# A change to a kernel

A Trainium2 kernel in Tile for eight cores. Each change is traced through the code before it is run; then its result is given, and at the end why.

## The inputs

From the reference program:

~~~python
D_MODEL = 1024
BATCH = 1
SEQ = 2048
DEPTH = 1
CHUNK = 64
SB_BLOCK = 128
EPS = 1e-6
DN_HEADS = 4
DN_DK = 128
DN_DV = 128
DN_CONV = 4
SB_HEADS = 8
SB_DH = 64
DN_WIDTH = DN_HEADS * DN_DV
SB_WIDTH = SB_HEADS * SB_DH
N_BRANCH = 2
A_QKV1 = 2 * DN_HEADS * DN_DK + DN_WIDTH
A_Z1 = A_QKV1 + DN_WIDTH
A_B1 = A_Z1 + DN_HEADS
A_A1 = A_B1 + DN_HEADS
B_QKV1 = A_A1 + 3 * SB_WIDTH
B_Z1 = B_QKV1 + SB_WIDTH
G1 = B_Z1 + N_BRANCH * D_MODEL
PROJ_WIDTH = G1
kernel_name = 'hybrid_deltanet_stickbreaking_gated_merge'
_drawn_inputs = setup_float32
def setup_float32(seed: int = 0) -> dict:
    key = jax.random.key(0)
    ks = jax.random.split(key, 14)
    f32 = jnp.float32
    nl = DEPTH
    nrm = jax.random.normal
    x = nrm(ks[0], (BATCH, SEQ, D_MODEL), f32)
    norm_gain = 1.0 + 0.02 * nrm(ks[1], (nl, D_MODEL), f32)
    w_in = nrm(ks[2], (nl, D_MODEL, PROJ_WIDTH), f32) * D_MODEL ** -0.5
    b_gate = 0.02 * nrm(ks[3], (nl, N_BRANCH * D_MODEL), f32)
    conv_w = nrm(ks[4], (nl, DN_CONV, A_QKV1), f32) * DN_CONV ** -0.5
    a_log = jnp.log(jax.random.uniform(ks[5], (nl, DN_HEADS), f32, minval=1.0, maxval=16.0))
    dt = jnp.exp(jax.random.uniform(ks[6], (nl, DN_HEADS), f32,
                                    minval=math.log(1e-3), maxval=math.log(1e-1)))
    dt_bias = dt + jnp.log(-jnp.expm1(-dt))
    dn_out_gain = 1.0 + 0.02 * nrm(ks[7], (nl, DN_DV), f32)
    sb_q_gain = 1.0 + 0.02 * nrm(ks[8], (nl, SB_DH), f32)
    sb_k_gain = 1.0 + 0.02 * nrm(ks[9], (nl, SB_DH), f32)
    w_up_a = nrm(ks[10], (nl, DN_WIDTH, D_MODEL), f32) * DN_WIDTH ** -0.5
    w_up_b = nrm(ks[11], (nl, SB_WIDTH, D_MODEL), f32) * SB_WIDTH ** -0.5
    w_out = nrm(ks[12], (nl, D_MODEL, D_MODEL), f32) * D_MODEL ** -0.5
    return {'x': x, 'norm_gain': norm_gain, 'w_in': w_in, 'b_gate': b_gate, 'conv_w': conv_w,
            'a_log': a_log, 'dt_bias': dt_bias, 'dn_out_gain': dn_out_gain,
            'sb_q_gain': sb_q_gain, 'sb_k_gain': sb_k_gain, 'w_up_a': w_up_a,
            'w_up_b': w_up_b, 'w_out': w_out}
def setup_float32(seed=0):
    import zlib
    import numpy as np
    out = dict(_drawn_inputs(seed))
    spreads = {}
    factors = {'norm_gain': 4.413,
     'b_gate': 8.0,
     'a_log': 2.764,
     'dn_out_gain': 8.0,
     'sb_q_gain': 8.0,
     'sb_k_gain': 8.0}
    for name, (base, spread) in spreads.items():
        noise = np.random.default_rng([zlib.crc32(name.encode()), seed]).standard_normal(out[name].shape)
        drawn = base * np.exp(spread * noise) if base else spread * noise
        out[name] = __import__('jax').numpy.asarray(drawn.astype(out[name].dtype))
    for name, factor in factors.items():
        out[name] = (out[name] * factor).astype(out[name].dtype)
    return out
def setup_inputs():
    return {k: jnp.asarray(v).astype(jnp.bfloat16) for k, v in setup_float32(0).items()}
~~~

## The kernel

This version passes the check below. Parts that the changes do not touch are left out, as marked.

~~~python
import numpy as np
import ml_dtypes
import concourse.bass as bass
from concourse import mybir
BF = mybir.dt.bfloat16
F32 = mybir.dt.float32
A = mybir.ActivationFunctionType
OP = mybir.AluOpType
AX = mybir.AxisListType
GROUPS = [list(range(8))]
S, D = 2048, 1024
NT = 8
CB = 2056
CG = 4104
def input_shard_spec():
    return {"x": (None, ("core_a", "core_b", "hbm"), None)}
def _constants():
    i = np.arange(128)
    r, c = i[:, None], i[None, :]
    cols = {}
    cols["ident"] = (r == c)
    cols["suf"] = (r >= c)
# ... lines 23 to 41 left out
def kernel(tc, ins, outs):
    nc = tc.nc
    PSUM = bass.MemoryType.PSUM
    x, w_in = ins["x"], ins["w_in"]
    out = outs[0]
    pid = nc.partition_id()
    hd = pid // 2
# ... lines 49 to 54 left out
    with contextlib.ExitStack() as es:
        P = es.enter_context(tc.tile_pool(name="big", bufs=1))
        W = es.enter_context(tc.tile_pool(name="work", bufs=2))
        PG = es.enter_context(tc.tile_pool(name="pg", bufs=3, space=PSUM))
        PB = es.enter_context(tc.tile_pool(name="pb", bufs=2, space=PSUM))
        PA = es.enter_context(tc.tile_pool(name="pa", bufs=2, space=PSUM))
        PT = es.enter_context(tc.tile_pool(name="pt", bufs=1, space=PSUM))
        early = contextlib.ExitStack()
        E = early.enter_context(tc.tile_pool(name="early", bufs=1))
        late = []
        EARLY = {"u", "wgT", "wgR", "wsT", "wsR", "dg", "prm", "tbb", "sqn", "actqk", "kbt", "dec", "qn"}
        LATE = {"rb", "oas", "wfin"}
        def t1(shape, dt, name):
            pool = E if name in EARLY else late[0] if name in LATE else P
            return pool.tile(shape, dt, name=name)
        def g3():
            return PG.tile([128, 4, 128], F32, name="g3", tag="pg")
        xs = t1([128, 2, D], BF, "xs")
# ... lines 73 to 76 left out
        C = {k: cbt[:, o:o + n] for k, (o, n) in off.items()}
        ident = C["ident"]
        W2 = w_in[0]
        def wcols(start, n):
            return W2[:, bass.ds(start, n)].rearrange("(k p) c -> p k c", p=128)
        ng8 = t1([8, 128], BF, "ng8")
# ... lines 83 to 85 left out
        sf = t1([128, 1], F32, "sf")
# ... lines 87 to 106 left out
        man = contextlib.ExitStack()
        man.enter_context(tc.manual_schedule(engines={mybir.EngineType.Activation}))
# ... lines 109 to 112 left out
        mh = t1([128, 4], F32, "mh")
        nc.vector.memset(mh[:], -0.5)
        xT = [t1([128, 8, 128], BF, "xT%d" % t) for t in range(2)]
        xn = E.tile([128, 2, D], BF, name="xn", tag="e4")
# ... lines 117 to 119 left out
        ppn = PA.tile([128, 8], BF, name="ppn", tag="pa")
# ... lines 121 to 123 left out
        for t in range(2):
# ... lines 125 to 128 left out
            pt = PG.tile([128, 8, 128], BF, name="ptr", tag="pg")
# ... lines 130 to 132 left out
        xa = [P.tile([128, 8, 8, 128], BF, name="xa%d" % t, tag="xa%d" % t) for t in range(2)]
        with tc.collective(replica_groups=GROUPS, shared_outs=[xa[0][:], xa[1][:]], sems=2) as cc:
            incs = [cc.remote_dma_broadcast_einops(xa[t][:], xT[t][:], remote_sem=cc.sems[t], repeat="R p k f -> S p R k f") for t in range(2)]
            for t in range(2):
                cc.wait_inc(cc.sems[t], incs[t], acquire=[xa[t][:]])
        ppf = PA.tile([128, 128], BF, name="ppf", tag="pa")
        nc.tensor.transpose(ppf[:], prm[:], ident)
        nc.vector.tensor_copy(pf[:, 8:37], ppf[:, 8:37])
        def held(dst, src):
            one = dst
            while len(one.shape) > 2:
                one = one[:, 0]
            nc.gpsimd.tensor_copy(one[0:1, 0:1], xa[0][0:1, 0, 0, 0:1])
            nc.sync.dma_start(dst, src)
# ... lines 147 to 155 left out
        wgc = [P.tile([128, 8, 512], BF, name="wg%d" % c, tag="wg%d" % c) for c in range(4)]
# ... lines 157 to 164 left out
        for p in range(2):
            for b in range(3):
# ... lines 167 to 170 left out
                if p:
                    ph = PA.tile([128, 4], F32, name="ph", tag="pa")
# ... lines 173 to 178 left out
        cva = E.tile([128, 1024], F32, name="cva", tag="e4")
# ... lines 180 to 195 left out
        def norm(b, n):
            dst, on = ((qn, "o128"), (kn, "ones"))[b]
            sl = slice(512 * n, 512 * n + 512)
            pn = g3()
            nc.tensor.matmul(pn[:].rearrange("p a f -> p (a f)"), C[on], sqn[:, b, sl], start=True, stop=True)
            rr = W.tile([128, 512], F32, name="rr")
            nc.scalar.activation(rr[:], pn[:].rearrange("p a f -> p (a f)"), A.Ln, bias=epx[:, b:b + 1])
            nc.scalar.activation(rr[:], rr[:], A.Exp, scale=-0.5)
            nc.vector.tensor_tensor(dst[:, sl], actqk[:, b, sl], rr[:], OP.mult)
        norm(1, 0)
        norm(1, 1)
        zg = t1([128, NT, 128], BF, "zg")
        ba = t1([128, NT, 2], F32, "ba")
        for t0, n in ((0, 3), (3, 3), (6, 2)):
            pz = PB.tile([128, 3, 136], F32, name="pz", tag="pb")
            for j in range(n):
                t = t0 + j
                for k in range(8):
                    nc.tensor.matmul(pz[:, j, :], xa[t % 2][:, bass.ds(s4 + t // 2, 1), k, :].rearrange("p o f -> p (o f)"), wgR[:, k, :], start=(k == 0), stop=(k == 7))
            nc.vector.tensor_copy(ba[:, t0:t0 + n, 0:1], pz[:, 0:n, bass.ds(128 + hd, 1)])
            nc.vector.tensor_copy(ba[:, t0:t0 + n, 1:2], pz[:, 0:n, bass.ds(132 + hd, 1)])
            nc.vector.tensor_copy(zg[:, t0:t0 + n, :], pz[:, 0:n, 0:128])
        albf = t1([128, 2], F32, "albf")
        nc.vector.tensor_copy(albf[:], alb[:])
        negA = t1([128, 1], F32, "negA")
# ... lines 221 to 223 left out
        gx = t1([128, 2, NT], F32, "gx")
        beta = t1([128, NT], F32, "beta")
        nc.vector.tensor_scalar(gx[:, 0, :], ba[:, :, 1], albf[:, 1:2], None, OP.add)
        nc.vector.tensor_scalar_mul(gx[:, 1, :], gx[:, 0, :], -1.0)
        nc.vector.tensor_tensor(gx[:, 1, :], gx[:, 0, :], gx[:, 1, :], OP.min)
        nc.scalar.activation(gx[:, 1, :], gx[:, 1, :], A.Exp)
        nc.scalar.activation(gx[:, 1, :], gx[:, 1, :], A.Ln, bias=1.0)
        nc.vector.scalar_tensor_tensor(gg[:], gx[:, 0, :], 0.0, gx[:, 1, :], OP.max, OP.add)
        nc.vector.tensor_scalar_mul(gg[:], gg[:], negA[:, 0:1])
# ... lines 233 to 235 left out
        pgc = PA.tile([128, 3, NT], F32, name="pgc", tag="pa")
# ... lines 237 to 243 left out
        bge = t1([128, NT], F32, "bge")
        nc.vector.tensor_tensor(bge[:], beta[:], egs[:, 0, :], OP.mult)
        tgf = E.tile([128, NT, 128], F32, name="tgf", tag="e4")
        tbb = t1([128, NT, 128], BF, "tbb")
        b8 = [128, NT, 128]
        nc.vector.tensor_tensor(tgf[:], triF.unsqueeze(1).to_broadcast(b8), gg[:].unsqueeze(2).to_broadcast(b8), OP.mult)
        nc.vector.tensor_tensor(tbb[:], ident.unsqueeze(1).to_broadcast(b8), beta[:].unsqueeze(2).to_broadcast(b8), OP.mult)
        egl = []
        dec = t1([128, NT, 128], BF, "dec")
        qd = t1([128, 1024], BF, "qd")
        kbt = t1([128, 1024], BF, "kbt")
        for n in range(2):
            sl = slice(512 * n, 512 * n + 512)
            pg = g3()
            nc.tensor.matmul(pg[:], onesF, tgf[:, 4 * n:4 * n + 4, :], start=True, stop=True)
            pb = g3()
            nc.tensor.matmul(pb[:], C["ones"], tbb[:, 4 * n:4 * n + 4, :], start=True, stop=True)
            nc.vector.tensor_tensor(kbt[:, sl], kn[:, sl], pb[:].rearrange("p a b -> p (a b)"), OP.mult)
            dm = W.tile([128, 4, 128], F32, name="dm", bufs=1)
            for j in range(4):
                t = 4 * n + j
                nc.vector.scalar_tensor_tensor(dm[:, j, :], pg[:, j, :], ngc[:, t:t + 1], C["neg"], OP.add, OP.add)
            nc.scalar.activation(dec[:, 4 * n:4 * n + 4, :], dm[:], A.Exp)
            eg = W.tile([128, 512], BF, name="eg")
            nc.scalar.activation(eg[:], pg[:].rearrange("p a b -> p (a b)"), A.Exp)
            egl.append(eg)
        MT = t1([128, NT, 128], BF, "MT")
        QK = t1([128, NT, 128], BF, "QK")
        Xc = P.tile([128, NT, 128], BF, name="Xc", tag="Xc")
        Yc = t1([128, NT, 128], BF, "Yc")
        def bc(m):
            return m.unsqueeze(1).to_broadcast([128, 4, 128])
        for n in range(2):
            tl = slice(4 * n, 4 * n + 4)
            pk = g3()
            for j in range(4):
                sl = slice(128 * (4 * n + j), 128 * (4 * n + j) + 128)
                nc.tensor.matmul(pk[:, j, :], kn[:, sl], kbt[:, sl], start=True, stop=True)
            nc.vector.tensor_tensor(MT[:, tl, :], pk[:], dec[:, tl, :], OP.mult)
            c0 = W.tile([128, 4, 128], BF, name="cl%d" % n, bufs=3)
            nc.vector.tensor_tensor(c0[:], MT[:, tl, :], bc(C["m0"]), OP.mult)
            nc.vector.tensor_tensor(Yc[:, tl, :], bc(ident), c0[:], OP.subtract)
            px = PA.tile([128, 4, 128], BF, name="px", tag="pa")
            for j in range(4):
                nc.tensor.transpose(px[:, j, :], Yc[:, 4 * n + j, :], ident)
            nc.scalar.copy(Xc[:, tl, :], px[:])
        def qpart(n):
            tl = slice(4 * n, 4 * n + 4)
            norm(0, n)
            pq = g3()
            for j in range(4):
                sl = slice(128 * (4 * n + j), 128 * (4 * n + j) + 128)
                nc.tensor.matmul(pq[:, j, :], kn[:, sl], qn[:, sl], start=True, stop=True)
            nc.vector.tensor_tensor(QK[:, tl, :], pq[:], dec[:, tl, :], OP.mult)
            sl = slice(512 * n, 512 * n + 512)
            nc.gpsimd.tensor_tensor(qd[:, sl], qn[:, sl], egl[n][:], OP.mult)
        vz = t1([128, 16, 128], BF, "vz")
        def vproj(t0):
            pv = PB.tile([128, 4, 128], F32, name="pv", tag="pb")
            for j in range(4):
                t = t0 + j
                for k in range(8):
                    nc.tensor.matmul(pv[:, j, :], xa[t % 2][:, t // 2, k, :], wsR[:, k, :], start=(k == 0), stop=(k == 7))
            nc.vector.tensor_copy(vz[:, t0:t0 + 4, :], pv[:])
        qk = P.tile([128, S], BF, name="qk", tag="qk")
        kT = P.tile([64, S], BF, name="kT", tag="kT")
# ... lines 310 to 315 left out
        def qkproj(h, p):
            pq = PB.tile([128, 4, 128], F32, name="pq", tag="pb")
            for k in range(8):
                nc.tensor.matmul(pq[:], wsT[:, k, :], xa[p][:, 4 * h:4 * h + 4, k, :], start=(k == 0), stop=(k == 7))
            qr = qrs[h, p] = W.tile([128, 4, 128], F32, name="qr", bufs=4)
            nc.vector.tensor_copy(qr[:], pq[:])
        def qknorm(h, p):
            qr = qrs[h, p]
            sq = W.tile([128, 4, 128], BF, name="sqb")
            nc.scalar.activation(sq[:], qr[:], A.Square)
            pn = PA.tile([128, 4, 128], F32, name="pn", tag="pa")
            nc.tensor.matmul(pn[:], C["bd"], sq[:], start=True, stop=True)
            rr = W.tile([128, 4, 128], F32, name="rr")
            nc.scalar.activation(rr[:], pn[:], A.Ln, bias=epx[:, 1:2])
            nc.scalar.activation(rr[:], rr[:], A.Exp, scale=-0.5)
            dst = qkv[:, 4 * h:4 * h + 4, p, :]
            nc.vector.scalar_tensor_tensor(dst, qr[:], qks[:, 0:1], rr[:], OP.mult, OP.mult)
            nc.sync.dma_start(ktv[:, 4 * h:4 * h + 4, p, :], dst[64:128])
        vp = t1([128, 16, 64], BF, "vp")
        def shifted(ps, h, stop):
            v8 = vz[:, 8 * h:8 * h + 8, 0:64]
            nc.tensor.matmul(ps[:], C["sh"], v8, start=True, stop=False)
            lo = 1 if h == 0 else 0
            nc.tensor.matmul(ps[:, lo:8, :], C["sh0"], vz[:, 8 * h + lo - 1:8 * h + 7, 0:64], start=False, stop=stop)
        def diffs(h):
            pd = PB.tile([128, 8, 64], F32, name="pd", tag="pb")
            shifted(pd, h, True)
            nc.vector.tensor_tensor(vp[:, 8 * h:8 * h + 8, :], pd[:], vz[:, 8 * h:8 * h + 8, 0:64], OP.subtract)
        b4 = [128, 4, 128]
        def level(n, l):
            tl = slice(4 * n, 4 * n + 4)
            cl = W.tile(b4, BF, name="cl%d" % n, bufs=3)
            (nc.vector if l < 3 else nc.gpsimd).tensor_tensor(cl[:], MT[:, tl, :], bc(C["m%d" % l]), OP.mult)
            pT = g3()
            for j in range(4):
                nc.tensor.matmul(pT[:, j, :], cl[:, j, :], Xc[:, 4 * n + j, :], start=True, stop=True)
            IT = W.tile(b4, BF, name="IT%d" % n)
            nc.vector.tensor_tensor(IT[:], bc(ident), pT[:], OP.subtract)
            if l < 6:
                pX = g3()
                for j in range(4):
                    nc.tensor.matmul(pX[:, j, :], Yc[:, 4 * n + j, :], IT[:, j, :], start=True, stop=True)
            pY = g3()
            for j in range(4):
                nc.tensor.matmul(pY[:, j, :], IT[:, j, :], Yc[:, 4 * n + j, :], start=True, stop=True)
            if l < 6:
                nc.scalar.copy(Xc[:, tl, :], pX[:])
            nc.scalar.copy(Yc[:, tl, :], pY[:])
        def rows(n):
            tl = slice(4 * n, 4 * n + 4)
            pt = PA.tile([128, 4, 256], BF, name="ptk", tag="pa")
            for j in range(4):
                t = 4 * n + j
                sl = slice(128 * t, 128 * t + 128)
                nc.tensor.transpose(pt[:, j, 0:128], kn[:, sl], ident)
                nc.tensor.transpose(pt[:, j, 128:256], actv[:, sl], ident)
            nc.vector.tensor_tensor(kg[:, tl, 0:128], pt[:, :, 0:128], bge[:, tl].unsqueeze(2).to_broadcast(b4), OP.mult)
            nc.vector.tensor_tensor(kg[:, tl, 128:256], pt[:, :, 128:256], beta[:, tl].unsqueeze(2).to_broadcast(b4), OP.mult)
            nc.vector.tensor_tensor(kd[:, tl, :], pt[:, :, 0:128], egs[:, 2, tl].unsqueeze(2).to_broadcast(b4), OP.mult)
        def solve(n):
            tl = slice(4 * n, 4 * n + 4)
            for t in (4 * n, 4 * n + 2):
                pw = PG.tile([128, 2, 256], F32, name="pw", tag="pg")
                for j in range(2):
                    nc.tensor.matmul(pw[:, j, :], Yc[:, t + j, :], kg[:, t + j, :], start=True, stop=True)
                nc.scalar.copy(wu[:, t:t + 2, :], pw[:])
            p1 = g3()
            for j in range(4):
                nc.tensor.matmul(p1[:, j, :], wu[:, 4 * n + j, 0:128], kd[:, 4 * n + j, :], start=True, stop=True)
            for j in range(4):
                t = 4 * n + j
                nc.vector.scalar_tensor_tensor(AT[:, t, :], ident, egs[:, 1, t:t + 1], p1[:, j, :], OP.mult, OP.subtract)
            p2 = g3()
            for j in range(4):
                nc.tensor.matmul(p2[:, j, :], kd[:, 4 * n + j, :], wu[:, 4 * n + j, 128:256], start=True, stop=True)
            nc.scalar.copy(Bm[:, tl, :], p2[:])
        def wtr(n):
            tl = slice(4 * n, 4 * n + 4)
            p3 = g3()
            for j in range(4):
                nc.tensor.matmul(p3[:, j, :], kg[:, 4 * n + j, 0:128], Yc[:, 4 * n + j, :], start=True, stop=True)
            nc.scalar.copy(wT[:, tl, :], p3[:])
        def chain(St, first, ts):
            for t in ts:
                if first and t == 0:
                    nc.vector.tensor_copy(St[:, 1, :], Bm[:, 0, :])
                    continue
                if not first and t == NT - 1:
                    break
                pS = PA.tile([128, 128], F32, name="pS", tag="pa")
                nc.tensor.matmul(pS[:], AT[:, t, :], St[:, t, :], start=True, stop=True)
                nc.vector.tensor_tensor(St[:, t + 1, :], pS[:], Bm[:, t, :], OP.add)
        oacc = t1([128, 16, 64], F32, "oacc")
        def sb_z(k0):
            pz = PB.tile([128, 2, 256], F32, name="psz", tag="pb")
            for j in range(2):
                kb = k0 + j
                w = 256 if kb < 15 else 128
                nc.tensor.matmul(pz[:, j, 0:w], kT[:, 128 * kb:128 * kb + 128], qk[0:64, 128 * kb:128 * kb + w], start=True, stop=True)
            if k0 < 14:
                nc.scalar.activation(sp[:, k0:k0 + 2, :], pz[:], A.Softplus)
            else:
                nc.scalar.activation(sp[:, 14, :], pz[:, 0, :], A.Softplus)
                nc.scalar.activation(sp[:, 15, 0:128], pz[:, 1, 0:128], A.Softplus)
            k2 = C["kltq"].unsqueeze(1).to_broadcast([128, 2, 128])
            nc.gpsimd.tensor_tensor(sp[:, k0:k0 + 2, 0:128], sp[:, k0:k0 + 2, 0:128], k2, OP.mult)
        def sb_f(k0):
            pe = PB.tile([128, 2, 256], F32, name="pe", tag="pb")
            if k0 < 14:
                nc.tensor.matmul(pe[:], C["suf"], sp[:, k0:k0 + 2, :], start=True, stop=False)
                nc.tensor.matmul(pe[:, :, 128:256], C["ones"], sp[:, k0 + 1:k0 + 3, 0:128], start=False, stop=True)
                nc.scalar.activation(Fm[:, k0:k0 + 2, :], pe[:], A.Exp, scale=-1.0)
            else:
                nc.tensor.matmul(pe[:, 0, :], C["suf"], sp[:, 14, :], start=True, stop=False)
                nc.tensor.matmul(pe[:, 0, 128:256], C["ones"], sp[:, 15, 0:128], start=False, stop=True)
                nc.tensor.matmul(pe[:, 1, 0:128], C["suf"], sp[:, 15, 0:128], start=True, stop=True)
                nc.scalar.activation(Fm[:, 14, :], pe[:, 0, :], A.Exp, scale=-1.0)
                nc.scalar.activation(Fm[:, 15, 0:128], pe[:, 1, 0:128], A.Exp, scale=-1.0)
            k2 = C["kltq"].unsqueeze(1).to_broadcast([128, 2, 128])
            nc.vector.tensor_tensor(Fm[:, k0:k0 + 2, 0:128], Fm[:, k0:k0 + 2, 0:128], k2, OP.mult)
        def sb_av(h):
            po = PB.tile([128, 8, 64], F32, name="po", tag="pb")
            shifted(po, h, False)
            for j in range(8):
                b = 8 * h + j
                if b:
                    nc.tensor.matmul(po[:, j, :], Fm[:, b - 1, 128:256], vp[:, b - 1, :], start=False, stop=False)
                nc.tensor.matmul(po[:, j, :], Fm[:, b, 0:128], vp[:, b, :], start=False, stop=(j == 7))
            nc.vector.tensor_copy(oacc[:, 8 * h:8 * h + 8, :], po[:])
        gt = t1([128, 16, 256], BF, "gt")
        hbg = t1([128, 17], F32, "hbg")
        pgt = PT.tile([128, 2, 256], F32, name="pgt")
        def gate(m):
            pg = pgt[:, m % 2, :]
            for t in range(2):
                for k in range(8):
                    nc.tensor.matmul(pg[:, 128 * t:128 * t + 128], wgc[m // 4][:, k, 128 * (m % 4):128 * (m % 4) + 128], xT[t][:, k, :], start=(k == 0), stop=(k == 7))
            nc.scalar.activation(gt[:, m, :], pg, A.Tanh, bias=hbg[:, m:m + 1], scale=0.5)
        qkproj(0, 0)
        qkproj(0, 1)
        level(0, 1)
        level(1, 1)
        qkproj(1, 0)
        qkproj(1, 1)
        qknorm(0, 0)
        qknorm(0, 1)
        level(0, 2)
        level(1, 2)
        qknorm(1, 0)
        qknorm(1, 1)
        level(0, 3)
        level(1, 3)
        for t0 in range(0, 16, 4):
            vproj(t0)
        qpart(0)
        qpart(1)
        diffs(0)
        diffs(1)
        early.close()
        late.append(es.enter_context(tc.tile_pool(name="late", bufs=1, reuse_waits="tile")))
        wfin = t1([128, 16, D], BF, "wfin")
        wua, wub, wo = wfin[:, 0:4, :], wfin[:, 4:8, :], wfin[:, 8:16, :]
        for w, nm in ((wub, "w_up_b"), (wua, "w_up_a"), (wo, "w_out")):
            nc.sync.dma_start(w, ins[nm][0].rearrange("(k p) c -> p k c", p=128))
        x1 = P.tile([128, 8, 1024], BF, name="x1", tag="xa1")
        kg = x1[:, 0:2, :].rearrange("p a (t f) -> p (a t) f", f=256)
        wu = x1[:, 2:4, :].rearrange("p a (t f) -> p (a t) f", f=256)
        kd, wT, AT, Bm = (x1[:, i, :].rearrange("p (t f) -> p t f", f=128) for i in range(4, 8))
        spF = P.tile([128, 2, 16, 256], BF, name="spF", tag="xa0")
        sp, Fm = spF[:, 0], spF[:, 1]
        rows(0)
        rows(1)
        sb_z(0)
        sb_z(2)
        level(0, 4)
        level(1, 4)
        sb_z(4)
        sb_z(6)
        sb_z(8)
        level(0, 5)
        level(1, 5)
        sb_z(10)
        sb_z(12)
        sb_z(14)
        man.close()
        nc.vector.tensor_copy(hbg[0:1, :], sp[0:1, 15, 0:17])
        nc.vector.tensor_scalar_mul(hbg[:, 0:16], bgf, 0.5)
        nc.vector.memset(hbg[:, 16:17], 0.0)
        level(0, 6)
        level(1, 6)
        for k0 in range(0, 16, 2):
            sb_f(k0)
        S1 = t1([128, NT + 1, 128], BF, "S1")
        solve(0)
        chain(S1, True, range(0, 4))
        solve(1)
        chain(S1, True, range(4, 8))
        wtr(0)
        wtr(1)
        Sg = t1([128, 8, 128], BF, "Sg")
        with tc.collective(replica_groups=GROUPS, shared_outs=[Sg[:]], sems=1) as cc:
            (recv,) = cc.sems
            inc = cc.remote_dma_broadcast_einops(Sg[:], S1[:, NT, :], remote_sem=recv, repeat="R p f -> S p R f")
            cc.wait_inc(recv, inc, acquire=[Sg[:]])
        sb_av(0)
        sb_av(1)
        zh = P.tile([128, 2, 16, 64], BF, name="zh", tag="Yz")
        zt, zu = zh[:, 0], zh[:, 1]
        nc.scalar.activation(zu, vz[:, :, 64:128], A.Tanh, scale=0.5, bias=hbg[:, 16:17])
        nc.vector.scalar_tensor_tensor(zt, zu, 1.0, vz[:, :, 64:128], OP.add, OP.mult)
        th = zh[:, 1].rearrange("p (t a) f -> p t (a f)", a=2)
        nc.scalar.activation(th, zg[:], A.Tanh, scale=0.5, bias=hbg[:, 16:17])
        nc.vector.scalar_tensor_tensor(zg[:], th, 1.0, zg[:], OP.add, OP.mult)
        nc.gpsimd.tensor_tensor(zg[:], zg[:], dng[:].unsqueeze(1).to_broadcast([128, NT, 128]), OP.mult)
        fm = t1([1, 1], F32, "fm")
        fi = t1([1, 1], mybir.dt.int32, "fi")
        nc.vector.tensor_reduce(fm[:], Fm[0:1, 1:15, 128:256], AX.XY, OP.max)
        nc.vector.tensor_scalar(fi[:], fm[:], 0.0, None, OP.is_gt)
        for m in range(8, 16):
            gate(m)
        ET = mybir.EngineType
        flag = nc.values_load(fi[0:1, 0:1], engines=[ET.PE, ET.Activation, ET.DVE], min_val=0, max_val=1)
        sFx = P.tile([128, 2, 16, 128], BF, name="sFx", tag="wg2")
        spx, Fx = sFx[:, 0], sFx[:, 1]
        with tc.If(flag > 0):
            for b in range(2, 16):
                for k0 in range(0, b - 1, 4):
                    n = min(4, b - 1 - k0)
                    pz = PB.tile([128, 4, 128], F32, name="pfz", tag="pb")
                    for j in range(n):
                        nc.tensor.matmul(pz[:, j, :], kT[:, 128 * (k0 + j):128 * (k0 + j) + 128], qk[0:64, 128 * b:128 * b + 128], start=True, stop=True)
                    nc.scalar.activation(spx[:, k0:k0 + n, :], pz[:, 0:n, :], A.Softplus)
                for k0 in range(0, b - 1, 4):
                    n = min(4, b - 1 - k0)
                    pe = PB.tile([128, 4, 128], F32, name="pfe", tag="pb")
                    nc.tensor.matmul(pe[:, 0:n, :], C["suf"], spx[:, k0:k0 + n, :], start=True, stop=True)
                    nc.scalar.activation(Fx[:, k0:k0 + n, :], pe[:, 0:n, :], A.Exp, scale=-1.0)
                pcar = PA.tile([128, 16], F32, name="pcar", tag="pa")
                for kb in range(b + 1):
                    st = spx[:, kb, :] if kb < b - 1 else sp[:, b - 1, 128:256] if kb == b - 1 else sp[:, b, 0:128]
                    nc.tensor.matmul(pcar[:], st, C["step"][:, 16 - kb:32 - kb], start=(kb == 0), stop=(kb == b))
                ce = W.tile([128, 16], F32, name="ce")
                nc.scalar.activation(ce[:], pcar[:], A.Exp, scale=-1.0)
                for k0 in range(0, b - 1, 8):
                    n = min(8, b - 1 - k0)
                    po = PB.tile([128, 8, 64], F32, name="pfo", tag="pb")
                    for j in range(n):
                        nc.tensor.matmul(po[:, j, :], Fx[:, k0 + j, :], vp[:, k0 + j, :], start=True, stop=True)
                    ow = W.tile([128, 8, 64], F32, name="ow", bufs=1)
                    nc.vector.tensor_tensor(ow[:, 0:n, :], po[:, 0:n, :], ce[:, k0:k0 + n].unsqueeze(2).to_broadcast([128, n, 64]), OP.mult)
                    orow = W.tile([128, 64], F32, name="orow", bufs=1)
                    nc.vector.tensor_reduce(orow[:], ow[:, 0:n, :].rearrange("p k d -> p d k"), AX.X, OP.add)
                    nc.vector.tensor_tensor(oacc[:, b, :], oacc[:, b, :], orow[:], OP.add)
        ob = P.tile([128, 16, 64], BF, name="ob", tag="kT")[:]
        nc.vector.scalar_tensor_tensor(ob, oacc[:], 0.5, zt, OP.mult, OP.mult)
        rb = t1([128, 8, 2, 64], BF, "rb")
        with tc.collective(replica_groups=GROUPS, shared_outs=[rb[:]], sems=1) as cc:
            i1 = cc.remote_dma_broadcast_einops(rb[:], ob, remote_sem=cc.sems[0], rearrange="R p (S t) f -> S p R t f", sizes={"S": 8, "t": 2})
            cc.wait_inc(cc.sems[0], i1, acquire=[rb[:]])
        S2 = P.tile([128, NT, 128], BF, name="S2", tag="Xc")
        nc.vector.tensor_scalar_mul(S2[:, 0, :], Sg[:, bass.ds(2 * hd, 1), :].rearrange("p o f -> p (o f)"), sf[:, 0:1])
        oas = t1([128, 16, 128], BF, "oas")
        ss = t1([128, NT], F32, "sso")
        ro = t1([128, NT], F32, "ro")
        def outp(n):
            tl = slice(4 * n, 4 * n + 4)
            pv = g3()
            for j in range(4):
                nc.tensor.matmul(pv[:, j, :], wT[:, 4 * n + j, :], S2[:, 4 * n + j, :], start=True, stop=True)
            vn = W.tile([128, 4, 128], BF, name="vn")
            nc.vector.tensor_tensor(vn[:], wu[:, tl, 128:256], pv[:], OP.subtract)
            po = g3()
            for j in range(4):
                t = 4 * n + j
                nc.tensor.matmul(po[:, j, :], qd[:, 128 * t:128 * t + 128], S2[:, t, :], start=True, stop=False)
                nc.tensor.matmul(po[:, j, :], QK[:, t, :], vn[:, j, :], start=False, stop=True)
            for j in range(4):
                jk = W.tile([128, 128], BF, name="jk")
                nc.scalar.activation(jk[:], po[:, j, :], A.Square, accum_out=ss[:, 4 * n + j:4 * n + j + 1])
            nc.vector.tensor_scalar(ss[:, tl], ss[:, tl], 4.0 / 128, 4e-6, OP.mult, OP.add)
            nc.gpsimd.tensor_tensor(ro[:, tl], ss[:, tl], mh[:], OP.pow)
            for j in range(4):
                t = 4 * n + j
                nc.vector.scalar_tensor_tensor(oas[:, t, :], po[:, j, :], ro[:, t:t + 1], zg[:, t, :], OP.mult, OP.mult)
            nc.scalar.copy(oas[:, 8 + 4 * n:12 + 4 * n, :], oas[:, tl, :])
        chain(S2, False, range(0, 3))
        outp(0)
        chain(S2, False, range(3, 8))
        outp(1)
        for m in range(8):
            gate(m)
        ra = P.tile([128, 8, 2, 128], BF, name="ra", tag="qk")
        with tc.collective(replica_groups=GROUPS, shared_outs=[ra[:]], sems=1) as cc:
            i0 = cc.remote_dma_broadcast_einops(ra[:], oas[:], remote_sem=cc.sems[0], rearrange="R p (S t) f -> S p R t f", sizes={"S": 8, "t": 2})
            cc.wait_inc(cc.sems[0], i0, acquire=[ra[:]])
        ro4 = P.tile([128, 4, 2, 4, 128], BF, name="ro4", tag="wg2")
        rbS = ro4[:, 0].rearrange("p t c (h f) -> p t (c h) f", h=2)
        nc.vector.tensor_copy(rbS, rb[:].rearrange("p h t f -> p t h f"))
        obT = ro4[:, 1]
        mbuf = P.tile([128, 2, 8, 128], F32, name="mbuf", tag="wg3")
        gtv = gt[:].rearrange("p m (t f) -> p t m f", t=2)
        for t in range(2):
            pt2 = PA.tile([128, 4, 128], BF, name="pto2", tag="pa")
            for c in range(4):
                nc.tensor.transpose(pt2[:, c, :], rbS[:, t, 2 * c:2 * c + 2, :].rearrange("p h f -> p (h f)"), ident)
            nc.vector.tensor_copy(obT[:, t], pt2[:])
            for m0 in (0, 4):
                pb = PB.tile([128, 4, 128], F32, name="pyb", tag="pb")
                for j in range(4):
                    m = m0 + j
                    for c in range(4):
                        nc.tensor.matmul(pb[:, j, :], wub[:, c, 128 * m:128 * m + 128], obT[:, t, c, :], start=(c == 0), stop=(c == 3))
                nc.vector.scalar_tensor_tensor(mbuf[:, t, m0:m0 + 4, :], gtv[:, t, 8 + m0:12 + m0, :], 1.0, pb[:], OP.add, OP.mult)
        rs = (pid // 4)
        raS = ro4[:, 2]
        ra5 = ra[:].rearrange("p (h s) t f -> p h s t f", s=2)
        oaT = ro4[:, 3]
        mg = P.tile([128, 2, 8, 128], BF, name="mg", tag="wg0")
        yo = [P.tile([128, D], BF, name="yo%d" % t, tag="yo%d" % t) for t in range(2)]
        ya = [P.tile([128, 8, D], BF, name="ya%d" % t, tag="xa%d" % t) for t in range(2)]
        for t in range(2):
            nc.vector.tensor_copy(raS[:, t], ra5[:, :, bass.ds(rs, 1), t, :].rearrange("p h o f -> p h (o f)"))
            pt = PA.tile([128, 4, 128], BF, name="pto", tag="pa")
            for c in range(4):
                nc.tensor.transpose(pt[:, c, :], raS[:, t, c, :], ident)
            nc.vector.tensor_copy(oaT[:, t], pt[:])
            for m0 in (0, 4):
                pa = PB.tile([128, 4, 128], F32, name="pya", tag="pb")
                for j in range(4):
                    m = m0 + j
                    for c in range(4):
                        nc.tensor.matmul(pa[:, j, :], wua[:, c, 128 * m:128 * m + 128], oaT[:, t, c, :], start=(c == 0), stop=(c == 3))
                ma = W.tile([128, 4, 128], F32, name="qr", bufs=4)
                nc.vector.scalar_tensor_tensor(ma[:], gtv[:, t, m0:m0 + 4, :], 1.0, pa[:], OP.add, OP.mult)
                nc.vector.tensor_tensor(mg[:, t, m0:m0 + 4, :], ma[:], mbuf[:, t, m0:m0 + 4, :], OP.add)
            for e in range(2):
                py = PG.tile([128, 512], F32, name="py", tag="pg")
                for m in range(8):
                    nc.tensor.matmul(py[:], mg[:, t, m, :], wo[:, m, 512 * e:512 * e + 512], start=(m == 0), stop=(m == 7))
                nc.vector.scalar_tensor_tensor(yo[t][:, 512 * e:512 * e + 512], py[:], 0.5, xs[:, t, 512 * e:512 * e + 512], OP.mult, OP.add)
        with tc.collective(replica_groups=GROUPS, shared_outs=[ya[0][:], ya[1][:]], sems=2) as cc:
            incs = [cc.remote_dma_broadcast_einops(ya[t][:], yo[t][:], remote_sem=cc.sems[t], repeat="R p d -> S p R d") for t in range(2)]
            for t in range(2):
                cc.wait_inc(cc.sems[t], incs[t], acquire=[ya[t][:]])
        ov = out[0].rearrange("(r t p) d -> t p r d", r=8, p=128)
        for t in range(2):
            nc.sync.dma_start(ov[t], ya[t][:])
~~~

## The check

Each version is built for the chip and then run in the instruction-level simulator with its race detector on. The run must end, and the outputs must be finite and agree with the reference within bounds. A version can fail by a data race, a semaphore race, a deadlock, NaN or inf, wrong values, a read of memory that it has not written, or a refusal by the build. The simulator fills memory that was never written with NaN and refuses most reads of bytes that still belong to an earlier tile. Tile gives a tile its slot at its first write; tiles of one tag take their slots in the order in which the code first writes them, while other ready work may be reordered; a deadlock over slots is found when the kernel is built. The race detector takes semaphore waits and drains, with what follows from them, as order. Queue order serves between TensorE's matmuls and transposes, except in the row-tile case below; on another engine it does not order a compute instruction's write after an earlier compute instruction's read, whatever the distance. It also counts as data races, when nothing orders them, two engines on one PSUM bank and 32-partition quadrant, reads included; two matmuls from different row tiles of one tiling mode into one bank and quadrant; and two Pool instructions in which different Q7 cores both read or both write the same 16 partitions, the cores being counted from each operand's start partition. A wait on an engine's compute instruction covers its earlier compute instructions. Most reads of SBUF or PSUM bytes last written under another tensor's name are refused, padding included.

## Change 1, to the kernel above

~~~diff
--- before.py
+++ after.py
@@ -2,6 +2,12 @@
 import ml_dtypes
 import concourse.bass as bass
 from concourse import mybir
+from concourse.libnrt import (
+    TRN2_NUM_CORES_PER_NODE as NODE,
+    PhysicalAddress,
+    get_dma_mask_from_physical,
+    logical_to_physical_core_id,
+)
 BF = mybir.dt.bfloat16
 F32 = mybir.dt.float32
 A = mybir.ActivationFunctionType
@@ -203,7 +209,6 @@
             nc.scalar.activation(rr[:], rr[:], A.Exp, scale=-0.5)
             nc.vector.tensor_tensor(dst[:, sl], actqk[:, b, sl], rr[:], OP.mult)
         norm(1, 0)
-        norm(1, 1)
         zg = t1([128, NT, 128], BF, "zg")
         ba = t1([128, NT, 2], F32, "ba")
         for t0, n in ((0, 3), (3, 3), (6, 2)):
@@ -214,7 +219,8 @@
                     nc.tensor.matmul(pz[:, j, :], xa[t % 2][:, bass.ds(s4 + t // 2, 1), k, :].rearrange("p o f -> p (o f)"), wgR[:, k, :], start=(k == 0), stop=(k == 7))
             nc.vector.tensor_copy(ba[:, t0:t0 + n, 0:1], pz[:, 0:n, bass.ds(128 + hd, 1)])
             nc.vector.tensor_copy(ba[:, t0:t0 + n, 1:2], pz[:, 0:n, bass.ds(132 + hd, 1)])
-            nc.vector.tensor_copy(zg[:, t0:t0 + n, :], pz[:, 0:n, 0:128])
+            nc.scalar.copy(zg[:, t0:t0 + n, :], pz[:, 0:n, 0:128])
+            norm(*((1, 1), (0, 0), (0, 1))[t0 // 3])
         albf = t1([128, 2], F32, "albf")
         nc.vector.tensor_copy(albf[:], alb[:])
         negA = t1([128, 1], F32, "negA")
@@ -247,12 +253,12 @@
         tbb = t1([128, NT, 128], BF, "tbb")
         b8 = [128, NT, 128]
         nc.vector.tensor_tensor(tgf[:], triF.unsqueeze(1).to_broadcast(b8), gg[:].unsqueeze(2).to_broadcast(b8), OP.mult)
-        nc.vector.tensor_tensor(tbb[:], ident.unsqueeze(1).to_broadcast(b8), beta[:].unsqueeze(2).to_broadcast(b8), OP.mult)
+        nc.gpsimd.tensor_tensor(tbb[:], ident.unsqueeze(1).to_broadcast(b8), beta[:].unsqueeze(2).to_broadcast(b8), OP.mult)
         egl = []
         dec = t1([128, NT, 128], BF, "dec")
         qd = t1([128, 1024], BF, "qd")
         kbt = t1([128, 1024], BF, "kbt")
-        for n in range(2):
+        def decay(n):
             sl = slice(512 * n, 512 * n + 512)
             pg = g3()
             nc.tensor.matmul(pg[:], onesF, tgf[:, 4 * n:4 * n + 4, :], start=True, stop=True)
@@ -273,7 +279,7 @@
         Yc = t1([128, NT, 128], BF, "Yc")
         def bc(m):
             return m.unsqueeze(1).to_broadcast([128, 4, 128])
-        for n in range(2):
+        def mstart(n):
             tl = slice(4 * n, 4 * n + 4)
             pk = g3()
             for j in range(4):
@@ -289,7 +295,6 @@
             nc.scalar.copy(Xc[:, tl, :], px[:])
         def qpart(n):
             tl = slice(4 * n, 4 * n + 4)
-            norm(0, n)
             pq = g3()
             for j in range(4):
                 sl = slice(128 * (4 * n + j), 128 * (4 * n + j) + 128)
@@ -445,30 +450,39 @@
         gt = t1([128, 16, 256], BF, "gt")
         hbg = t1([128, 17], F32, "hbg")
         pgt = PT.tile([128, 2, 256], F32, name="pgt")
+        def ghalf(m, t):
+            pg = pgt[:, m % 2, :]
+            for k in range(8):
+                nc.tensor.matmul(pg[:, 128 * t:128 * t + 128], wgc[m // 4][:, k, 128 * (m % 4):128 * (m % 4) + 128], xT[t][:, k, :], start=(k == 0), stop=(k == 7))
+            if t:
+                nc.scalar.activation(gt[:, m, :], pg, A.Tanh, bias=hbg[:, m:m + 1], scale=0.5)
         def gate(m):
-            pg = pgt[:, m % 2, :]
-            for t in range(2):
-                for k in range(8):
-                    nc.tensor.matmul(pg[:, 128 * t:128 * t + 128], wgc[m // 4][:, k, 128 * (m % 4):128 * (m % 4) + 128], xT[t][:, k, :], start=(k == 0), stop=(k == 7))
-            nc.scalar.activation(gt[:, m, :], pg, A.Tanh, bias=hbg[:, m:m + 1], scale=0.5)
+            ghalf(m, 0)
+            ghalf(m, 1)
         qkproj(0, 0)
+        qknorm(0, 0)
+        decay(0)
         qkproj(0, 1)
+        qknorm(0, 1)
+        decay(1)
+        qkproj(1, 0)
+        qknorm(1, 0)
+        mstart(0)
+        mstart(1)
         level(0, 1)
+        qkproj(1, 1)
+        qknorm(1, 1)
         level(1, 1)
-        qkproj(1, 0)
-        qkproj(1, 1)
-        qknorm(0, 0)
-        qknorm(0, 1)
+        vproj(0)
+        vproj(4)
         level(0, 2)
         level(1, 2)
-        qknorm(1, 0)
-        qknorm(1, 1)
+        qpart(0)
+        qpart(1)
+        vproj(8)
+        vproj(12)
         level(0, 3)
         level(1, 3)
-        for t0 in range(0, 16, 4):
-            vproj(t0)
-        qpart(0)
-        qpart(1)
         diffs(0)
         diffs(1)
         early.close()
@@ -483,33 +497,29 @@
         kd, wT, AT, Bm = (x1[:, i, :].rearrange("p (t f) -> p t f", f=128) for i in range(4, 8))
         spF = P.tile([128, 2, 16, 256], BF, name="spF", tag="xa0")
         sp, Fm = spF[:, 0], spF[:, 1]
-        rows(0)
-        rows(1)
-        sb_z(0)
-        sb_z(2)
+        for k0 in range(0, 8, 2):
+            sb_z(k0)
         level(0, 4)
-        level(1, 4)
-        sb_z(4)
-        sb_z(6)
-        sb_z(8)
-        level(0, 5)
-        level(1, 5)
-        sb_z(10)
-        sb_z(12)
-        sb_z(14)
+        for k0 in range(8, 16, 2):
+            sb_z(k0)
         man.close()
         nc.vector.tensor_copy(hbg[0:1, :], sp[0:1, 15, 0:17])
         nc.vector.tensor_scalar_mul(hbg[:, 0:16], bgf, 0.5)
         nc.vector.memset(hbg[:, 16:17], 0.0)
+        level(1, 4)
+        rows(0)
+        level(0, 5)
+        level(1, 5)
+        rows(1)
         level(0, 6)
         level(1, 6)
-        for k0 in range(0, 16, 2):
-            sb_f(k0)
         S1 = t1([128, NT + 1, 128], BF, "S1")
         solve(0)
         chain(S1, True, range(0, 4))
         solve(1)
         chain(S1, True, range(4, 8))
+        for k0 in range(0, 16, 2):
+            sb_f(k0)
         wtr(0)
         wtr(1)
         Sg = t1([128, 8, 128], BF, "Sg")
@@ -531,7 +541,7 @@
         fi = t1([1, 1], mybir.dt.int32, "fi")
         nc.vector.tensor_reduce(fm[:], Fm[0:1, 1:15, 128:256], AX.XY, OP.max)
         nc.vector.tensor_scalar(fi[:], fm[:], 0.0, None, OP.is_gt)
-        for m in range(8, 16):
+        for m in range(8, 8 + 5):
             gate(m)
         ET = mybir.EngineType
         flag = nc.values_load(fi[0:1, 0:1], engines=[ET.PE, ET.Activation, ET.DVE], min_val=0, max_val=1)
@@ -566,52 +576,83 @@
                     orow = W.tile([128, 64], F32, name="orow", bufs=1)
                     nc.vector.tensor_reduce(orow[:], ow[:, 0:n, :].rearrange("p k d -> p d k"), AX.X, OP.add)
                     nc.vector.tensor_tensor(oacc[:, b, :], oacc[:, b, :], orow[:], OP.add)
+        man = contextlib.ExitStack()
+        man.enter_context(tc.manual_schedule(engines={ET.PE, ET.DVE, ET.Activation}))
+        fill = [(m, t) for m in list(range(8 + 5, 16)) + list(range(8)) for t in range(2)]
+        def filler(n=1):
+            for _ in range(n):
+                if fill:
+                    ghalf(*fill.pop(0))
+        S2 = P.tile([128, NT, 128], BF, name="S2", tag="Xc")
+        oas = t1([128, 16, 128], BF, "oas")
+        ss = t1([128, NT], F32, "sso")
+        ro = t1([128, NT], F32, "ro")
         ob = P.tile([128, 16, 64], BF, name="ob", tag="kT")[:]
+        rb = t1([128, 8, 2, 64], BF, "rb")
+        ra = P.tile([128, 8, 2, 128], BF, name="ra", tag="qk")
+        vns, pos = {}, {}
+        def opv(n):
+            tl = slice(4 * n, 4 * n + 4)
+            pv = g3()
+            for j in range(4):
+                nc.tensor.matmul(pv[:, j, :], wT[:, 4 * n + j, :], S2[:, 4 * n + j, :], start=True, stop=True)
+            vn = vns[n] = W.tile([128, 4, 128], BF, name="vn")
+            nc.vector.tensor_tensor(vn[:], wu[:, tl, 128:256], pv[:], OP.subtract)
+        def opo(n):
+            po = pos[n] = g3()
+            for j in range(4):
+                t = 4 * n + j
+                nc.tensor.matmul(po[:, j, :], qd[:, 128 * t:128 * t + 128], S2[:, t, :], start=True, stop=False)
+                nc.tensor.matmul(po[:, j, :], QK[:, t, :], vns[n][:, j, :], start=False, stop=True)
+            for j in range(4):
+                jk = W.tile([128, 128], BF, name="jk")
+                nc.scalar.activation(jk[:], po[:, j, :], A.Square, accum_out=ss[:, 4 * n + j:4 * n + j + 1])
+        def oend(n):
+            po = pos[n]
+            tl = slice(4 * n, 4 * n + 4)
+            nc.vector.tensor_scalar(ss[:, tl], ss[:, tl], 4.0 / 128, 4e-6, OP.mult, OP.add)
+            nc.gpsimd.tensor_tensor(ro[:, tl], ss[:, tl], mh[:], OP.pow)
+            for j in range(4):
+                t = 4 * n + j
+                nc.vector.scalar_tensor_tensor(oas[:, t, :], po[:, j, :], ro[:, t:t + 1], zg[:, t, :], OP.mult, OP.mult)
+            nc.scalar.copy(oas[:, 8 + 4 * n:12 + 4 * n, :], oas[:, tl, :])
+        def step(t):
+            chain(S2, False, [t])
+        nc.vector.tensor_scalar_mul(S2[:, 0, :], Sg[:, bass.ds(2 * hd, 1), :].rearrange("p o f -> p (o f)"), sf[:, 0:1])
+        step(0)
+        filler()
+        step(1)
         nc.vector.scalar_tensor_tensor(ob, oacc[:], 0.5, zt, OP.mult, OP.mult)
-        rb = t1([128, 8, 2, 64], BF, "rb")
         with tc.collective(replica_groups=GROUPS, shared_outs=[rb[:]], sems=1) as cc:
             i1 = cc.remote_dma_broadcast_einops(rb[:], ob, remote_sem=cc.sems[0], rearrange="R p (S t) f -> S p R t f", sizes={"S": 8, "t": 2})
             cc.wait_inc(cc.sems[0], i1, acquire=[rb[:]])
-        S2 = P.tile([128, NT, 128], BF, name="S2", tag="Xc")
-        nc.vector.tensor_scalar_mul(S2[:, 0, :], Sg[:, bass.ds(2 * hd, 1), :].rearrange("p o f -> p (o f)"), sf[:, 0:1])
-        oas = t1([128, 16, 128], BF, "oas")
-        ss = t1([128, NT], F32, "sso")
-        ro = t1([128, NT], F32, "ro")
-        def outp(n):
-            tl = slice(4 * n, 4 * n + 4)
-            pv = g3()
-            for j in range(4):
-                nc.tensor.matmul(pv[:, j, :], wT[:, 4 * n + j, :], S2[:, 4 * n + j, :], start=True, stop=True)
-            vn = W.tile([128, 4, 128], BF, name="vn")
-            nc.vector.tensor_tensor(vn[:], wu[:, tl, 128:256], pv[:], OP.subtract)
-            po = g3()
-            for j in range(4):
-                t = 4 * n + j
-                nc.tensor.matmul(po[:, j, :], qd[:, 128 * t:128 * t + 128], S2[:, t, :], start=True, stop=False)
-                nc.tensor.matmul(po[:, j, :], QK[:, t, :], vn[:, j, :], start=False, stop=True)
-            for j in range(4):
-                jk = W.tile([128, 128], BF, name="jk")
-                nc.scalar.activation(jk[:], po[:, j, :], A.Square, accum_out=ss[:, 4 * n + j:4 * n + j + 1])
-            nc.vector.tensor_scalar(ss[:, tl], ss[:, tl], 4.0 / 128, 4e-6, OP.mult, OP.add)
-            nc.gpsimd.tensor_tensor(ro[:, tl], ss[:, tl], mh[:], OP.pow)
-            for j in range(4):
-                t = 4 * n + j
-                nc.vector.scalar_tensor_tensor(oas[:, t, :], po[:, j, :], ro[:, t:t + 1], zg[:, t, :], OP.mult, OP.mult)
-            nc.scalar.copy(oas[:, 8 + 4 * n:12 + 4 * n, :], oas[:, tl, :])
-        chain(S2, False, range(0, 3))
-        outp(0)
-        chain(S2, False, range(3, 8))
-        outp(1)
-        for m in range(8):
-            gate(m)
-        ra = P.tile([128, 8, 2, 128], BF, name="ra", tag="qk")
+        filler()
+        step(2)
+        filler()
+        opv(0)
+        step(3)
+        filler()
+        step(4)
+        filler()
+        opo(0)
+        step(5)
+        filler()
+        step(6)
+        filler()
+        opv(1)
+        oend(0)
+        filler(2)
+        opo(1)
+        filler(4)
+        oend(1)
         with tc.collective(replica_groups=GROUPS, shared_outs=[ra[:]], sems=1) as cc:
             i0 = cc.remote_dma_broadcast_einops(ra[:], oas[:], remote_sem=cc.sems[0], rearrange="R p (S t) f -> S p R t f", sizes={"S": 8, "t": 2})
             cc.wait_inc(cc.sems[0], i0, acquire=[ra[:]])
+        filler(len(fill))
         ro4 = P.tile([128, 4, 2, 4, 128], BF, name="ro4", tag="wg2")
         rbS = ro4[:, 0].rearrange("p t c (h f) -> p t (c h) f", h=2)
         nc.vector.tensor_copy(rbS, rb[:].rearrange("p h t f -> p t h f"))
-        obT = ro4[:, 1]
+        obT, raS, oaT = ro4[:, 1], ro4[:, 2], ro4[:, 3]
         mbuf = P.tile([128, 2, 8, 128], F32, name="mbuf", tag="wg3")
         gtv = gt[:].rearrange("p m (t f) -> p t m f", t=2)
         for t in range(2):
@@ -619,6 +660,7 @@
             for c in range(4):
                 nc.tensor.transpose(pt2[:, c, :], rbS[:, t, 2 * c:2 * c + 2, :].rearrange("p h f -> p (h f)"), ident)
             nc.vector.tensor_copy(obT[:, t], pt2[:])
+        for t in range(2):
             for m0 in (0, 4):
                 pb = PB.tile([128, 4, 128], F32, name="pyb", tag="pb")
                 for j in range(4):
@@ -627,36 +669,62 @@
                         nc.tensor.matmul(pb[:, j, :], wub[:, c, 128 * m:128 * m + 128], obT[:, t, c, :], start=(c == 0), stop=(c == 3))
                 nc.vector.scalar_tensor_tensor(mbuf[:, t, m0:m0 + 4, :], gtv[:, t, 8 + m0:12 + m0, :], 1.0, pb[:], OP.add, OP.mult)
         rs = (pid // 4)
-        raS = ro4[:, 2]
         ra5 = ra[:].rearrange("p (h s) t f -> p h s t f", s=2)
-        oaT = ro4[:, 3]
         mg = P.tile([128, 2, 8, 128], BF, name="mg", tag="wg0")
-        yo = [P.tile([128, D], BF, name="yo%d" % t, tag="yo%d" % t) for t in range(2)]
+        yo = [P.tile([128, 512], BF, name="yo%d" % i, tag="yo%d" % i) for i in range(4)]
         ya = [P.tile([128, 8, D], BF, name="ya%d" % t, tag="xa%d" % t) for t in range(2)]
-        for t in range(2):
+        def rot(t):
             nc.vector.tensor_copy(raS[:, t], ra5[:, :, bass.ds(rs, 1), t, :].rearrange("p h o f -> p h (o f)"))
             pt = PA.tile([128, 4, 128], BF, name="pto", tag="pa")
             for c in range(4):
                 nc.tensor.transpose(pt[:, c, :], raS[:, t, c, :], ident)
             nc.vector.tensor_copy(oaT[:, t], pt[:])
-            for m0 in (0, 4):
-                pa = PB.tile([128, 4, 128], F32, name="pya", tag="pb")
-                for j in range(4):
-                    m = m0 + j
-                    for c in range(4):
-                        nc.tensor.matmul(pa[:, j, :], wua[:, c, 128 * m:128 * m + 128], oaT[:, t, c, :], start=(c == 0), stop=(c == 3))
-                ma = W.tile([128, 4, 128], F32, name="qr", bufs=4)
-                nc.vector.scalar_tensor_tensor(ma[:], gtv[:, t, m0:m0 + 4, :], 1.0, pa[:], OP.add, OP.mult)
-                nc.vector.tensor_tensor(mg[:, t, m0:m0 + 4, :], ma[:], mbuf[:, t, m0:m0 + 4, :], OP.add)
-            for e in range(2):
-                py = PG.tile([128, 512], F32, name="py", tag="pg")
-                for m in range(8):
-                    nc.tensor.matmul(py[:], mg[:, t, m, :], wo[:, m, 512 * e:512 * e + 512], start=(m == 0), stop=(m == 7))
-                nc.vector.scalar_tensor_tensor(yo[t][:, 512 * e:512 * e + 512], py[:], 0.5, xs[:, t, 512 * e:512 * e + 512], OP.mult, OP.add)
-        with tc.collective(replica_groups=GROUPS, shared_outs=[ya[0][:], ya[1][:]], sems=2) as cc:
-            incs = [cc.remote_dma_broadcast_einops(ya[t][:], yo[t][:], remote_sem=cc.sems[t], repeat="R p d -> S p R d") for t in range(2)]
-            for t in range(2):
-                cc.wait_inc(cc.sems[t], incs[t], acquire=[ya[t][:]])
+        def upa(t, m0):
+            pa = PB.tile([128, 4, 128], F32, name="pya", tag="pb")
+            for j in range(4):
+                m = m0 + j
+                for c in range(4):
+                    nc.tensor.matmul(pa[:, j, :], wua[:, c, 128 * m:128 * m + 128], oaT[:, t, c, :], start=(c == 0), stop=(c == 3))
+            ma = W.tile([128, 4, 128], F32, name="qr", bufs=4)
+            nc.vector.scalar_tensor_tensor(ma[:], gtv[:, t, m0:m0 + 4, :], 1.0, pa[:], OP.add, OP.mult)
+            nc.vector.tensor_tensor(mg[:, t, m0:m0 + 4, :], ma[:], mbuf[:, t, m0:m0 + 4, :], OP.add)
+        def outproj(t, e):
+            py = PG.tile([128, 512], F32, name="py", tag="pg")
+            for m in range(8):
+                nc.tensor.matmul(py[:], mg[:, t, m, :], wo[:, m, 512 * e:512 * e + 512], start=(m == 0), stop=(m == 7))
+            nc.vector.scalar_tensor_tensor(yo[2 * t + e][:], py[:], 0.5, xs[:, t, 512 * e:512 * e + 512], OP.mult, OP.add)
+        rot(0)
+        rot(1)
+        upa(0, 0)
+        upa(0, 4)
+        upa(1, 0)
+        outproj(0, 0)
+        outproj(0, 1)
+        upa(1, 4)
+        outproj(1, 0)
+        outproj(1, 1)
+        man.close()
+        dst0 = {}
+        for nd in range(2):
+            for lg in range(NODE):
+                dst0[nd, lg] = logical_to_physical_core_id(lg - lg % 8, nd, trn_type="TRN2")
+        with tc.collective(replica_groups=GROUPS, shared_outs=[ya[0][:], ya[1][:]], sems=4) as cc:
+            for arm in tc.SwitchCoreId([ET.Pool], n=256):
+                rank = arm.logical % 8
+                nd = arm.node_id_4 & 1
+                pd = dst0[nd, arm.logical]
+                pa = PhysicalAddress.from_phys(pd)
+                for i in range(4):
+                    t, e = divmod(i, 2)
+                    cc.remote_dma(ya[t][:, rank, 512 * e:512 * e + 512], yo[i][:], remote_sem=cc.sems[i], pid=pa.pnc, routing_id=pa.rid, dma_engine_mask=get_dma_mask_from_physical(arm.pa.phys, pd))
+                if rank == 0:
+                    total = 0
+                    for lg in range(arm.logical, arm.logical + 8):
+                        total += bin(get_dma_mask_from_physical(logical_to_physical_core_id(lg, nd, trn_type="TRN2"), pd)).count("1")
+                    for i in range(4):
+                        t, e = divmod(i, 2)
+                        cc.wait_inc(cc.sems[i], total, acquire=[ya[t][:, :, 512 * e:512 * e + 512]])
         ov = out[0].rearrange("(r t p) d -> t p r d", r=8, p=128)
-        for t in range(2):
-            nc.sync.dma_start(ov[t], ya[t][:])
+        for i in range(4):
+            t, e = divmod(i, 2)
+            nc.sync.dma_start(ov[t][:, :, 512 * e:512 * e + 512], ya[t][:, :, 512 * e:512 * e + 512])
~~~

### Trace

1. The hunks, in order.
 - Imports: `NODE`, `PhysicalAddress`, the mask helper and the id helper.
 - `norm(1, 1)` moves into the `pz` loop, with `norm(0, 0)` and `norm(0, 1)`. The `zg` evacuation moves from DVE to ACT.
 - `tbb` moves to GpSimd. Two loops become `decay(n)` and `mstart(n)`. `qpart` loses its `norm`.
 - `gate` is split into `ghalf(m, t)` on `pgt`. The calls of qkproj, qknorm, decay, mstart, level, vproj and qpart are reordered.
 - `sb_z` goes earlier, `rows` later, and `sb_f` after the solves.
 - Gates 8..12 stay before the `If`. A second manual schedule follows it, with `opv`, `opo`, `oend` and `filler`, and tags pg, pa, pb, Xc, qk and kT.
 - The tail becomes `rot`, `upa` and `outproj`, and `yo` becomes four [128, 512] tiles.
 - The last collective becomes `SwitchCoreId` with `cc.remote_dma` to one destination and four semaphores. The output DMAs are cut in four.

2. Norm indices. `t0 // 3` for t0 = 0, 3, 6 gives 0, 1, 2, hence (1,1), (0,0), (0,1). With the earlier `norm(1, 0)`, every half of kn and qn is written once. kn is complete before `decay`, and qn before `qpart`. The producers of `actqk` and `sqn` lie in omitted lines ahead of `norm`. The `rr` tag rotates over two slots, each ending in a DVE read. Closed on the printed lines.

3. `nc.scalar.copy(zg..., pz...)`: ACT may read PSUM, and the output is bf16 in SBUF. DVE reads the same `pz` bank for `ba`. The Trainium skill counts two readers in one bank and quadrant as a collision, but Tile orders same-bank accesses of two engines within a tensor, so this closes. `tbb` on GpSimd has only SBUF operands (ident, beta, tbb), which is legal.

4. Are dec, kbt, MT, Xc and Yc written before use? Order: decay(0), decay(1), mstart(0), mstart(1), level(0,1). `kbt[:, sl]` and `dec` are ready for mstart, and Yc and Xc for level. `egl` is filled as [eg0, eg1], with two `eg` slots, before qpart(0) and qpart(1). Both qparts come before `early.close()`, so qn and dec are still live. Closed by call order.

5. x1 and spF reuse xa1 and xa0. Their last readers are qkproj(1,1) and vproj(12), both ahead of those tiles in the code. rows(0) precedes solve(0), as does rows(1), so kg and kd are written. All eight sb_z calls precede every sb_f; sb_f(0) reads sp blocks 0..2 and sb_f(14) reads 14 and 15. The wait is by data. Closed.

6. Gates. `fill` holds m = 13, 14, 15, 0..7, twice each: 22 halves. The calls before the ra collective take seven singles, then 2 and 4, so 13; `filler(len(fill))` takes the other 9. m = 8..11 use wgc[2] before sFx takes wg2. m = 13..15 use wgc[3] before mbuf takes wg3, and 0..3 use wgc[0] before mg. Closed.

7. Can a split gate lose accumulation? `(m, 0)` finishes k = 0..7 before another half starts. The next `start=True` in the bank clears bits, not data, as the Trainium skill says of PSUM, so the finished half survives. ACT reads only after t = 1, and Tile orders that read against the next gate's writes in the same bank. Closed.

8. Does the in-order tail deadlock over pg (3 slots)? pv0 is released by the vn subtraction. po0 stays until oend(0), pv1 overlaps it, and po1 comes after oend(0) in the code. At most three are live. pS needs one pa slot per step, freed by its DVE add. S2[0..3] are ready when opv(0) runs: step(0), step(1) and step(2) write slots 1, 2, 3. opv(1) needs slots 4..7: steps 3..6. The rb collective sends from ob alone, so no core's send waits on another's oend. No cycle found.

9. Tail tiles. rot(0) and rot(1) write oaT for both t before upa; mbuf is written in the preceding loop. mg[0] is complete after upa(0,0) and upa(0,4), ahead of outproj(0,0). mg[1] is complete after upa(1,4). yo index 2t+e covers 0..3. Closed.

10. Last collective. Before: `repeat="R p d -> S p R d"` delivered every yo to all eight cores, and every core waited. Now `pd = dst0[nd, arm.logical]` with `lg - lg % 8`: logical 0..7 all map to logical 0. The trip for rank 0 writes ya[..., 0, ...] on core 0; rank 3 writes row 3 on core 0; rank 7 writes row 7 on core 0. On core 0 the sum over `range(arm.logical, arm.logical + 8)` counts the mask bits of all eight senders, for each of four semaphores, so the wait is consistent on its face.

11. Who writes ya on cores 1..7? `cc.remote_dma` addresses only rank 0, and no other line writes `ya`. `cc.wait_inc` is under `if rank == 0`. Yet the final loop `nc.sync.dma_start(ov[t]..., ya[t]...)` stands outside the switch, so each core issues all four DMAs. On core 3, ya[0] sits in tag xa0, last written as spF (2·16·256·2 = 16384 bytes per partition, the whole of ya's 8·1024·2 = 16384). ya[1] sits in xa1, last written as x1 (16384 bytes).

12. Does anything close step 11? `shared_outs` names ya and can order slot release, but a declaration puts no bytes there. The stated check refuses most reads of bytes last written under another tensor's name. The output DMA on any nonzero rank reads spF's and x1's bytes, on every schedule. The remaining doubt is whether nonzero ranks are checked at all; no printed line restricts the output to rank 0.

13. Weighing. Steps 2 to 9 close. Step 11 stands and does not depend on timing: cores 1..7 read ya without a writer. If the read were allowed, the outputs there would be wrong values. The first failure expected is the refused read of another tile's bytes.

Verdict before the run: it reads memory that it has not written, or goes out of bounds (chance of passing: 36 in 100).

### Result

The version read memory that it had not written, or went out of bounds.

~~~text
concourse.bass_interp.WorkerFailure: Worker process crashed during simulation: 4 (exit code 1), 5 (exit code 1), 8 (exit code 1)
Worker 4 raised RuntimeError: Attempt to read data for sbuf tensor ya0_2464 (id: 200) accessed memory that's potentially conflicting with
- spF_958 (line 498, id: 103)
(The other workers' errors are in this exception's `raised`, and on stderr.)
~~~

## Trying a fix

Step 11 found it: worker 4's output DMA reads `ya0_2464` (id 200), whose slot last held `spF_958` (line 498, id 103). The `pd` line sends only to rank 0. Every core stores `ya`, so the four pieces must reach all eight; other workers' errors are not printed.

~~~diff
--- before.py
+++ after.py
@@ -705,24 +705,9 @@
         outproj(1, 1)
         man.close()
-        dst0 = {}
-        for nd in range(2):
-            for lg in range(NODE):
-                dst0[nd, lg] = logical_to_physical_core_id(lg - lg % 8, nd, trn_type="TRN2")
         with tc.collective(replica_groups=GROUPS, shared_outs=[ya[0][:], ya[1][:]], sems=4) as cc:
-            for arm in tc.SwitchCoreId([ET.Pool], n=256):
-                rank = arm.logical % 8
-                nd = arm.node_id_4 & 1
-                pd = dst0[nd, arm.logical]
-                pa = PhysicalAddress.from_phys(pd)
-                for i in range(4):
-                    t, e = divmod(i, 2)
-                    cc.remote_dma(ya[t][:, rank, 512 * e:512 * e + 512], yo[i][:], remote_sem=cc.sems[i], pid=pa.pnc, routing_id=pa.rid, dma_engine_mask=get_dma_mask_from_physical(arm.pa.phys, pd))
-                if rank == 0:
-                    total = 0
-                    for lg in range(arm.logical, arm.logical + 8):
-                        total += bin(get_dma_mask_from_physical(logical_to_physical_core_id(lg, nd, trn_type="TRN2"), pd)).count("1")
-                    for i in range(4):
-                        t, e = divmod(i, 2)
-                        cc.wait_inc(cc.sems[i], total, acquire=[ya[t][:, :, 512 * e:512 * e + 512]])
+            incs = [cc.remote_dma_broadcast_einops(ya[i // 2][:, :, 512 * (i % 2):512 * (i % 2) + 512], yo[i][:], remote_sem=cc.sems[i], repeat="R p d -> S p R d") for i in range(4)]
+            for i in range(4):
+                t, e = divmod(i, 2)
+                cc.wait_inc(cc.sems[i], incs[i], acquire=[ya[t][:, :, 512 * e:512 * e + 512]])
         ov = out[0].rearrange("(r t p) d -> t p r d", r=8, p=128)
         for i in range(4):
~~~

Each core now receives eight [128, 512] rows for each of four pieces, which fill both `ya` tiles before its four output DMAs. Each piece has its own semaphore with a count of 16, and no space is added. The risk is a broadcast into a column slice, which no printed line has tried, or a race or wrong value in the reordered middle part that the crash hid. Passing is likelier than not. Chance of passing: 80 in 100.

The patched version passed the check.

The run confirms that the read of `ya` is cured when all four pieces reach every core, and that a broadcast into a column slice builds and passes; the patched version was not run on a chip. The patch cures the fault. It gives up the send to a single core, with its switch and mask count; the four tiles, semaphores and output DMAs stay. Limiting the output loop to rank 0 would also remove these reads, and it serves only if `out` is not needed on the other cores.

## Why change 1 failed

The deciding rule, from the stated check, is that most reads of SBUF or PSUM bytes last written under another tensor's name are refused, and the output DMA's read of `ya` is one of them. Before the change the broadcast filled `ya` on every core. After it, the join only pads the count on the other ranks, so the wait passes with no bytes arrived. On a chip the unrepaired loop would store leftover bytes into `out` on those cores, wrong by the code alone (not run).

The trace in hindsight. The forecast was right. Step 11 decided it, with a fixed destination and an output loop outside the switch. Step 8 recounted: step t writes slot t+1, so steps 0..2 fill slots 1..3 and steps 3..6 fill slots 4..7; it holds. Step 6 recounted: 7 singles, 2 and 4 make 13, leaving 9 of 22; it holds. Step 5 is false in naming `qkproj(1,1)` as a last reader: `vproj(12)` comes later and reads both `xa` tiles, so it is the last reader of each; the order that step 5 concludes still holds. Step 2 rested on omitted lines for `actqk` and `sqn`. The result settles step 12's doubt for reads: those on ranks other than 0 are checked too. Whether `out` is compared there stays open, since the patched version stores the full rows on every core.

To carry over. When a broadcast to all cores becomes a send to one core, check that every later read of the receive buffer, the output DMAs included, is limited to that core or reads bytes that something else has last written under the receive buffer's own name on the other cores.
